# A change to a kernel

A Trainium2 kernel in Tile. Each change is traced through the code before it is run; then its result is given, and at the end why.

## The inputs

From the reference program:

~~~python
D_MODEL = 2048
BATCH = 1
SEQ = 512
DEPTH = 1
CHUNK = 64
D_MIX = D_MODEL
D_CONV = D_MIX // 2
CONV_GROUPS = 8
CONV_WIDTH = 3
D_GLA_V = D_MIX - D_CONV
GLA_HEADS = 4
GLA_DV = D_GLA_V // GLA_HEADS
GLA_DK = GLA_DV // 2
D_GLA_K = GLA_HEADS * GLA_DK
GATE_RANK = 16
GATE_NORMALIZER = 16.0
D_FF = 4 * D_MODEL
EPS = 1e-6
IN_SIZES = (D_CONV, D_CONV, D_CONV, D_GLA_K, D_GLA_K, D_GLA_V, D_GLA_V, GATE_RANK)
D_IN = sum(IN_SIZES)
kernel_name = "hymba_conv_gla_sqrelu_block"
_drawn_inputs = setup_inputs
def setup_inputs(seed: int = 0) -> dict:
    key = jax.random.key(seed)
    ks = jax.random.split(key, 14)
    f32 = jnp.float32
    nrm = lambda k, shape, s: jax.random.normal(k, shape, f32) * s
    gain = lambda k, shape: 1.0 + 0.02 * jax.random.normal(k, shape, f32)
    return {
        "x": jax.random.normal(ks[0], (BATCH, SEQ, D_MODEL), f32),
        "norm1_g": gain(ks[1], (DEPTH, D_MODEL)),
        "w_in": nrm(ks[2], (DEPTH, D_MODEL, D_IN), D_MODEL ** -0.5),
        "w_gate_up": nrm(ks[3], (DEPTH, GATE_RANK, D_GLA_K), GATE_RANK ** -0.5),
        "b_gate": nrm(ks[4], (DEPTH, D_GLA_K), 0.1),
        "conv_w": nrm(ks[5], (DEPTH, D_CONV, CONV_WIDTH), CONV_WIDTH ** -0.5),
        "conv_norm_g": gain(ks[6], (DEPTH, D_CONV)),
        "gla_norm_g": gain(ks[7], (DEPTH, GLA_DV)),
        "w_out": nrm(ks[8], (DEPTH, D_MIX, D_MODEL), D_MIX ** -0.5),
        "norm2_g": gain(ks[9], (DEPTH, D_MODEL)),
        "w_ff1": nrm(ks[10], (DEPTH, D_MODEL, D_FF), D_MODEL ** -0.5),
        "w_ff2": nrm(ks[11], (DEPTH, D_FF, D_MODEL), D_FF ** -0.5),
        "norm_f_g": gain(ks[12], (D_MODEL,)),
    }
def setup_inputs(seed=0):
    import zlib
    import numpy as np
    out = dict(_drawn_inputs(seed))
    spreads = {}
    factors = {'b_gate': 3.608,
     'conv_norm_g': 4.672,
     'gla_norm_g': 7.89,
     'norm2_g': 3.511,
     'norm_f_g': 2.913}
    for name, (base, spread) in spreads.items():
        noise = np.random.default_rng([zlib.crc32(name.encode()), seed]).standard_normal(out[name].shape)
        drawn = base * np.exp(spread * noise) if base else spread * noise
        out[name] = __import__('jax').numpy.asarray(drawn.astype(out[name].dtype))
    for name, factor in factors.items():
        out[name] = (out[name] * factor).astype(out[name].dtype)
    return out
~~~

## The kernel

This version passes the check below. Parts that the changes do not touch are left out, as marked.

~~~python
from contextlib import ExitStack
import concourse.bass as bass
import concourse.tile as tile
from concourse import mybir
from concourse.masks import make_identity
from concourse._compat import with_exitstack
F32 = mybir.dt.float32
F32R = mybir.dt.float32r
AF = mybir.ActivationFunctionType
ALU = mybir.AluOpType
PSUM = bass.MemoryType.PSUM
P = 128
SEQ = 512
D = 2048
NT = SEQ // P
KT = D // P
D_CONV = 1024
NG = 8
HEADS = 4
DK = 128
DV = 256
CHUNK = 64
NCHUNK = SEQ // CHUNK
RANK = 16
D_FF = 4 * D
EPS = 1e-6
UNIT = 1056
HALF = SEQ // 2
NPAIR = D_FF // (2 * P)
FORMS = (1, 5, 7, 3, 6, 2, 4)
RAWS = 4
ORDERS = ((1, 3, 2, 5, 7, 6, 4), (1, 6, 5, 3, 7, 2, 4))
NCB = 6
Q0, K0, V0, O0, A0 = 3072, 3584, 4096, 5120, 6144
@with_exitstack
def hymba_kernel(
    ctx, tc, x, x_t, w_low, w_v, w_pairs, w_feat, w_gate, conv_w, conv_g, g1, g2, gla_g, gf,
    w_out, w_out_tail, w_ff1, w_ff2, w_ff2_short, w_ff2_last, out,
):
    nc = tc.nc
    V, S, T, G = nc.vector, nc.scalar, nc.tensor, nc.gpsimd
    const = ctx.enter_context(tc.tile_pool(name="const", bufs=1))
    act = ctx.enter_context(tc.tile_pool(name="act", bufs=1))
    wp = ctx.enter_context(tc.tile_pool(name="wp", bufs=2))
    front = ctx.enter_context(ExitStack())
    ps = front.enter_context(tc.tile_pool(name="ps", bufs=1, space=PSUM))
    def bank(name, tag="mm"):
        return ps.tile([P, 512], F32, name=name, tag=tag, bufs={"mm": 4, "aux": 2, "one": 2}[tag])
    def const_tile(name, shape, dt=F32):
        return const.tile(shape, dt, name=name, tag=name)
    def unit(src, n, name, pieces=1, before=None):
        raw = wp.tile([P, UNIT], F32, name=f"raw_{name}", tag="raw", bufs=RAWS)
        hi = wp.tile([P, UNIT], F32R, name=f"hi_{name}", tag="hi", bufs=3)
        lo = wp.tile([P, UNIT], F32R, name=f"lo_{name}", tag="lo", bufs=3)
        m = n // pieces
        for p in range(pieces):
            c = slice(p * m, (p + 1) * m)
            if before:
                before(p)
            nc.sync.dma_start(raw[:, c], src[:, c])
            S.copy(hi[:, c], raw[:, c])
            V.tensor_tensor(out=lo[:, c], in0=raw[:, c], in1=hi[:, c].bitcast(F32), op=ALU.subtract)
        return hi, lo
    def mm3(dst, l, r, start, stop):
        T.matmul(dst, l[0], r[0], start=start, stop=False)
        T.matmul(dst, l[0], r[1], start=False, stop=False)
        T.matmul(dst, l[1], r[0], start=False, stop=stop)
    def slot(name, i, shape):
        return act.tile(shape, F32R, name=name, tag=f"s{i}")
    pair_tiles = {}
    def parts(name, kt):
        if kt % 2 == 0 or (name, kt // 2) not in pair_tiles:
            pair_tiles[name, kt // 2] = [
                slot(f"{name}{p}_{kt // 2}", kt // 2 + 8 * n, [P, 2, SEQ]) for n, p in enumerate("hl")
            ]
        return [t[:, kt % 2, :] for t in pair_tiles[name, kt // 2]]
    def split_scaled(src, g, name, kt):
        hi, lo = parts(name, kt)
        S.activation(hi, src, AF.Copy, scale=g)
        V.scalar_tensor_tensor(out=lo, in0=src, scalar=g, in1=hi.bitcast(F32), op0=ALU.mult, op1=ALU.subtract)
        return hi, lo
    def split(src, name, kt, into=None):
        hi, lo = into or parts(name, kt)
        S.copy(hi, src)
        V.tensor_tensor(out=lo, in0=src, in1=hi.bitcast(F32), op=ALU.subtract)
        return hi, lo
    def rsqrt_of(dst, a, pool, name):
        t = pool.tile(list(a.shape), F32, name=f"t_{name}", tag=f"rs_t{a.shape[1]}", bufs=1)
        if a.shape[1] == SEQ:
            S.activation(dst, a, AF.Abs_reciprocal_sqrt)
            for _ in range(2):
                S.activation(t, dst, AF.Square)
                V.scalar_tensor_tensor(out=t, in0=t, scalar=0.5, in1=a, op0=ALU.mult, op1=ALU.mult)
                V.scalar_tensor_tensor(out=dst, in0=t, scalar=1.5, in1=dst, op0=ALU.subtract, op1=ALU.mult)
            return
        S.activation(dst, a, AF.Sqrt)
        V.reciprocal(dst, dst)
        V.scalar_tensor_tensor(out=t, in0=dst, scalar=-0.5, in1=dst, op0=ALU.mult, op1=ALU.mult)
        V.tensor_tensor(out=t, in0=t, in1=a, op=ALU.mult)
        V.scalar_tensor_tensor(out=dst, in0=t, scalar=1.5, in1=dst, op0=ALU.add, op1=ALU.mult)
    def sum_parts(dst, w, hl):
        T.matmul(dst, w, hl[0], start=True, stop=False)
        T.matmul(dst, w, hl[1], start=False, stop=True)
    def mean_eps(a, ss, n):
        V.tensor_scalar(out=a, in0=ss, scalar1=1.0 / n, scalar2=EPS, op0=ALU.mult, op1=ALU.add)
    g1t = const_tile("g1t", [P, KT])
    nc.gpsimd.dma_start(g1t, g1)
    warm = const_tile("warm", [P, 1])
    V.memset(warm, 1.0)
    S.activation(warm, warm, AF.Copy, scale=warm)
    ident = const_tile("ident", [P, P])
    make_identity(nc, ident)
    g2t = const_tile("g2t", [P, KT])
    cgt = const_tile("cgt", [P, NG])
    cwt = const_tile("cwt", [P, 3 * NG])
    for t, s in ((g2t, g2), (cgt, conv_g), (cwt, conv_w)):
# ... lines 117 to 124 left out
    onesr = const_tile("onesr", [P, P], F32R)
# ... lines 126 to 130 left out
        base=0, channel_multiplier=1,
# ... lines 132 to 138 left out
    V.memset(block[CHUNK:, 1:2], 1.0 / 16.0)
    def feature_major(wsrc, src, name, hook=None):
        b = bank(f"fm_{name}")
        for kt in range(KT):
            if kt % 8 == 0:
                h, l = unit(wsrc[:, kt * P : (kt + 8) * P], 1024, f"{name}_{kt}")
            c = slice(kt % 8 * P, (kt % 8 + 1) * P)
            mm3(b, (h[:, c], l[:, c]), src[kt], kt == 0, kt == KT - 1)
            if hook:
                hook(kt)
        return b
    def token_major(src, wsrc, w0, nunit, ncol, ktu, name, put, hook=None, before=None, ready=()):
        bs = [bank(f"tm_{name}{i}") for i in range(NT)]
        last = nunit * ktu - 1
# ... lines 153 to 168 left out
    def load_quarters(src, i0, n, name):
        raws = []
        for q in range(4):
            raw = wp.tile([P, UNIT], F32, name=f"raw_{name}{q}", tag="raw", bufs=RAWS)
            nc.sync.dma_start(raw[:, :n], src[i0 + q])
            raws.append(raw[:, :n])
        return raws
    def split_w(src, n, name):
        hi = wp.tile([P, UNIT], F32R, name=f"hi_{name}", tag="hi", bufs=3)
        lo = wp.tile([P, UNIT], F32R, name=f"lo_{name}", tag="lo", bufs=3)
        S.copy(hi[:, :n], src)
        V.tensor_tensor(out=lo[:, :n], in0=src, in1=hi[:, :n].bitcast(F32), op=ALU.subtract)
        return hi, lo
    def plus(in0, in1, n, name, into=None):
        w = into
        if w is None:
            w = sums[-1].tile([P, 1024], F32, name=f"w_{name}", tag="w", bufs=2)[:, :n]
        V.tensor_tensor(out=w, in0=in0, in1=in1, op=ALU.add)
        return w
# ... lines 188 to 190 left out
        def parts_of(f):
            if f in (5, 6) and 1 not in w:
                w[1] = plus(b11, b12, n, f"{name}5")
                w["early"] = f == 6
            if f == 6:
                w[3] = plus(w[1], b21, n, f"{name}6", None if w["early"] else w[1])
            if f == 4:
                w[4] = plus(w[3], b22, n, f"{name}4", w[3])
            if f == 7:
                w[7] = plus(b11, b21, n, f"{name}7")
            v = {1: b12, 3: b21, 2: b22, 5: w.get(1), 6: w.get(3), 4: w.get(4), 7: w.get(7)}[f]
            return split_w(v, n, f"{name}{f}")
        return parts_of
    keep = front.enter_context(ExitStack())
    kp = keep.enter_context(tc.tile_pool(name="kp", bufs=1))
    kk = kp.tile([P, NT, 512], F32, name="kk", tag="kk")
    alow = kp.tile([P, NT, RANK], F32, name="alow", tag="alow")
    ss1 = kp.tile([P, NT, 2], F32, name="ss1", tag="ss1")
    a1 = kp.tile([P, NT], F32, name="a1", tag="a1")
    r1sq = kp.tile([P, NT], F32, name="r1sq", tag="r1sq")
    def along_free(dst, col, factor, name, pool):
        b = bank(f"{name}_ps", "one")
        d = None
        for i in range(NT + 1):
            if i:
                T.matmul(b[:, (i - 1) * P : i * P], onesg, d, start=True, stop=True)
            if i < NT:
                d = pool.tile([P, P], F32, name=f"{name}_d{i}", tag="diag", bufs=1)
                V.tensor_scalar_mul(d, ident, col[:, i : i + 1])
                yield
        S.activation(dst, b, AF.Copy, scale=factor)
    v_keep = [tc.dram_tile([P, NT, DV], F32, name=f"v_keep{h}") for h in range(HEADS)]
    og_keep = [tc.dram_tile([P, 2, SEQ], F32, name=f"og_keep{h}") for h in range(HEADS)]
    q_keep = [tc.dram_tile([P, 2, SEQ], F32, name=f"q_keep{h}") for h in range(HEADS // 2)]
    cb_keep = [tc.dram_tile([P, 2, SEQ], F32, name=f"cb_keep{h}") for h in range(NCB // 2)]
    u = []
    w_ready = []
    yt = [None] * KT
    banks_taken = [0]
    def next_bank(name):
        tag = ("mm", "mm", "mm", "mm", "aux", "aux", "one", "one")[banks_taken[0] % 8]
        banks_taken[0] += 1
        return bank(name, tag)
    with tc.tile_pool(name="mb", bufs=1) as mb:
        sums.append(mb)
        uforms = [{} for _ in range(KT // 2)]
        xp = [None] * (KT // 2)
        def x_pair(p):
            tag = ("b4", "b4", "w")[p % 3]
            xp[p] = mb.tile([P, 2, SEQ], F32, name=f"xt_{p}", tag=tag, bufs={"b4": 4, "w": 2}[tag])
            return xp[p]
        def load_u(p):
            part = x_pair(p)
            nc.sync.dma_start(part, x_t[:, 2 * p : 2 * p + 2, :])
            for m in range(2):
                S.activation(part[:, m, :], part[:, m, :], AF.Copy, scale=g1t[:, 2 * p + m : 2 * p + m + 1])
                u.append(parts("u", 2 * p + m))
            hi, lo = pair_tiles["u", p]
            S.copy(hi, part)
            V.tensor_tensor(out=lo, in0=part, in1=hi.bitcast(F32), op=ALU.subtract)
        def load_first(kt):
            part = (xp[kt // 2] if kt % 2 else x_pair(kt // 2))[:, kt % 2, :]
            nc.sync.dma_start(part, x_t[:, kt, :])
            S.activation(part, part, AF.Copy, scale=g1t[:, kt : kt + 1])
            u.append(split(part, "u", kt))
        def u_forms(p):
            b = xp[p].rearrange("p a (b c) -> p (a b) c", b=2)
            t75, t63 = (
                mb.tile([P, 2, HALF], F32, name=f"uf{n}_{p}", tag=("q", "t", "x", "v")[p % 2 * 2 + n]) for n in range(2)
# ... lines 260 to 265 left out
            hi, lo = (mb.tile([P, 4, HALF], F32R, name=f"U{q}{p}", tag=f"U{q}{p}") for q in "hl")
# ... lines 267 to 303 left out
        def norm1():
            for i in range(NT):
                for c in range(2):
                    xi = mb.tile([P, D // 2], F32, name=f"x_{i}{c}", tag="b4", bufs=4)
                    nc.gpsimd.dma_start(xi, x[i * P : (i + 1) * P, c * (D // 2) : (c + 1) * (D // 2)])
                    S.activation(xi, xi, AF.Square, accum_out=ss1[:, i, c : c + 1])
                    yield
            V.tensor_reduce(out=a1, in_=ss1, op=ALU.add, axis=mybir.AxisListType.X)
            mean_eps(a1, a1, D)
            rsqrt_of(r1, a1, mb, "r1")
            V.tensor_tensor(out=r1sq, in0=r1, in1=r1, op=ALU.mult)
            yield from along_free(r1b, r1, float(P), "r1b", mb)
        steps1 = norm1()
        def project_v(n):
            dst = {f: next_bank(f"v_{n}{f}") for f in ORDERS[1]}
            had = {}
            def value(f, name, in1, kind):
                t = mb.tile([P, 2, HALF], F32, name=f"{name}_{n}", tag=name)
                V.tensor_tensor(out=t, in0=dst[f].rearrange("p (a b) -> p a b", a=2), in1=in1, op=kind)
                had[name] = t
            def block(f, q, in1, kind):
                t = mb.tile([P, 2, HALF], F32, name=f"c{q}_{n}", tag="b4", bufs=4)
                V.tensor_tensor(out=t, in0=dst[f].rearrange("p (a b) -> p a b", a=2), in1=in1, op=kind)
                nc.gpsimd.dma_start(v_keep[2 * n + q % 2][:, q // 2 * 2 : q // 2 * 2 + 2, :], t)
            for grp in range(2):
                forms = block_forms(w_v, 4 * (2 * n + grp), 1024, f"v{n}{grp}")
                for f in ORDERS[grp]:
# ... lines 331 to 345 left out
                    if f == 1:
                        had["q"] = mb.tile([P, 2, HALF], F32, name=f"q_{n}", tag="q")
# ... lines 348 to 363 left out
        for _ in steps1:
            pass
        def feature_pair(g, name):
            forms = block_forms(w_pairs, 4 * g, 1024, name)
            def product(f, dst, start):
                hi, lo = forms(f)
                for p in range(KT // 2):
                    c = slice(p * P, (p + 1) * P)
                    sh, sl = uforms[p][f]
                    for m, (l, r) in enumerate(((hi, sh), (hi, sl), (lo, sh))):
                        T.matmul(
                            dst[:, :HALF], l[:, c], r, start=start and p == m == 0,
                            stop=p == KT // 2 - 1 and m == 2, skip_group_check=True,
                        )
            def half(tag):
                return mb.tile([P, HALF], F32, name=f"{tag}_{name}", tag=tag)
            ba, bc, bd, bb, be = (next_bank(f"{k}_{name}") for k in "acdbe")
            y = mb.tile([P, 2, SEQ], F32, name=f"y_{name}", tag="b4", bufs=4)
            product(1, ba, True)
            q1 = half("q")
            S.copy(q1, ba[:, :HALF])
            product(5, bc, True)
            q5 = half("x")
            S.copy(q5, bc[:, :HALF])
            product(7, bd, True)
            product(3, bc, False)
            product(6, bb, True)
            u_ = half("t")
            V.tensor_tensor(out=u_, in0=bb[:, :HALF], in1=q1, op=ALU.subtract)
            v_ = half("v")
            V.tensor_tensor(out=v_, in0=bd[:, :HALF], in1=u_, op=ALU.add)
            V.tensor_tensor(out=y[:, 0, :HALF], in0=bc[:, :HALF], in1=u_, op=ALU.add)
            V.tensor_tensor(out=y[:, 0, HALF:], in0=q5, in1=v_, op=ALU.add)
            product(2, ba, False)
            product(4, be, True)
            S.copy(y[:, 1, :HALF], ba[:, :HALF])
            V.tensor_tensor(out=y[:, 1, HALF:], in0=be[:, :HALF], in1=v_, op=ALU.subtract)
            return y
        for g in range(HEADS):
            y = feature_pair(g, f"og{g}")
            V.tensor_tensor(
                out=y, in0=y, in1=r1b.rearrange("p (a b) -> p a b", a=1).to_broadcast([P, 2, SEQ]), op=ALU.mult
            )
            S.activation(y, y, AF.Silu)
            nc.gpsimd.dma_start(og_keep[g], y)
        for g in range(2):
            nc.gpsimd.dma_start(q_keep[g], feature_pair(HEADS + g, f"q{g}"))
        for g in range(NCB // 2):
            nc.gpsimd.dma_start(cb_keep[g], feature_pair(HEADS + 2 + g, f"cb{g}"))
    with tc.tile_pool(name="mix", bufs=1, reuse_waits="tile") as mix:
        def wide(name, tag, bufs=1):
            return mix.tile([P, NT, 512], F32, name=name, tag=tag, bufs=bufs)
        r1sb = mix.tile([P, SEQ], F32, name="r1sb", tag="r1sb")
        eab = mix.tile([P, SEQ], F32, name="eab", tag="eab")
        graw = mix.tile([96, 512], F32, name="graw", tag="cv")
        g3 = mix.tile([96, 512], F32R, name="g3", tag="ca")
        kd = [kk, wide("kk_odd", "kk2")]
        al3 = mix.tile([P, NT, 96], F32R, name="al3", tag="al3")
        alt = mix.tile([96, SEQ], F32R, name="alt", tag="up")
        dec_ps = bank("dec", "one")
        dec = mix.tile([P, HEADS * NCHUNK], F32, name="dec_s", tag="dec_s")
        def gate_alt():
            b = bank("altr", "aux")
            for i in range(NT):
                T.transpose(b[:96, i * P : (i + 1) * P], al3[:, i, :].bitcast(F32), ident)
            S.copy(alt, b[:96, :])
        mag = wide("mag", "og0")
        ls = wide("ls", "og1")
        def gate_in(i):
            b = bank(f"lg_{i}", "aux")
            T.matmul(b, alt[:, i * P : (i + 1) * P], g3, start=True, stop=True)
            S.activation(mag[:, i, :], b, AF.Abs)
            V.tensor_scalar_min(ls[:, i, :], b, 0.0)
        def gate_log():
            S.activation(mag, mag, AF.Exp, scale=-1.0)
            S.activation(mag, mag, AF.Ln, bias=1.0)
            V.tensor_tensor(out=ls, in0=ls, in1=mag, op=ALU.subtract)
        def gate_decay(i):
            hl = [mix.tile([P, 512], F32R, name=f"ls{p}_{i}", tag=f"{'hc'[i % 2]}{p}") for p in "hl"]
# ... lines 443 to 445 left out
            t = mix.tile([P, 512], F32, name=f"ge_{i}", tag="ha")
# ... lines 447 to 462 left out
        def load_head(h):
            vv = mix.tile([P, NT, DV], F32, name=f"vv_{h}", tag="vv", bufs=3)
            nc.gpsimd.dma_start(vv, v_keep[h])
            qt = mix.tile([P, SEQ], F32, name=f"q_{h}", tag="q", bufs=3)
            nc.gpsimd.dma_start(qt, q_keep[h // 2][:, h % 2, :])
            vq[h] = vv, qt
        og = []
        def gate_setup():
# ... lines 471 to 486 left out
            )
        def gates():
            yield from (None,) * 10
            gate_setup()
            yield from (None,) * 6
            gate_alt()
            yield from along_free(eab, a1, float(P) * EPS, "eab", mix)
            V.tensor_copy(g3, graw)
            V.tensor_tensor(out=g3[32:64], in0=graw[32:64], in1=g3[32:64].bitcast(F32), op=ALU.subtract)
            yield from (None,) * 3
            for i in range(NT):
                gate_in(i)
                yield
            gate_log()
            yield from (None,) * 20
            for i in range(NT):
                gate_decay(i)
                yield from (None,) * 4
            og.extend(wide(f"og_{n}", f"og{n}") for n in range(2))
            for h in range(HEADS):
                nc.gpsimd.dma_start(og[h // 2][:, h % 2 * 2 : h % 2 * 2 + 2, :], og_keep[h])
        def gla(h):
            state = [None]
            o = [bank(f"o_{h}{d}", "aux") for d in range(2)]
            if h + 2 < HEADS:
                load_head(h + 2)
            vv, qt = vq[h]
            for c in range(NCHUNK):
                i = c // 2
                kv = bank(f"kv_{c}{h}", "one")
                T.matmul(
                    kv[:, :DV], kd[c % 2][:, i, h * DK : (h + 1) * DK], vv[:, i, :],
                    start=True, stop=True,
                )
                st = mix.tile([P, DV], F32, name=f"st_{c}{h}", tag="st", bufs=4)
                if c == 0:
                    V.tensor_copy(st, kv[:, :DV])
                else:
                    V.scalar_tensor_tensor(
                        out=st, in0=state[0], scalar=dec[:, h * NCHUNK + c : h * NCHUNK + c + 1],
                        in1=kv[:, :DV], op0=ALU.mult, op1=ALU.add,
                    )
                state[0] = st
                yield from (None,) * 4
                t = slice(c * CHUNK, (c + 1) * CHUNK)
                for d in range(2):
                    T.matmul(
                        o[d][:, t], st[:, d * P : (d + 1) * P], qt[:, t], start=True, stop=True,
                        skip_group_check=True,
                    )
            sq = [mix.tile([P, SEQ], F32, name=f"osq_{h}{d}", tag=f"hs{d}") for d in range(2)]
            for d in range(2):
                S.activation(sq[d], o[d], AF.Square)
            V.tensor_tensor(out=sq[0], in0=sq[0], in1=sq[1], op=ALU.add)
            hl = [mix.tile([P, SEQ], F32R, name=f"os{p}_{h}", tag=f"h{p}") for p in "hl"]
            split(sq[0], None, None, hl)
            yield from (None,) * 8
            m = bank(f"om_{h}", "one")
            sum_parts(m, onesr, hl)
            a = mix.tile([P, SEQ], F32, name=f"oa_{h}", tag="ha")
            V.scalar_tensor_tensor(out=a, in0=m, scalar=0.5 / DK, in1=eab, op0=ALU.mult, op1=ALU.add)
            rs = mix.tile([P, SEQ], F32, name=f"ors_{h}", tag="hs1")
            rsqrt_of(rs, a, mix, f"o{h}")
            for d in range(2):
                k = 2 * h + d
                g = og[k // 4][:, k % 4, :]
                t = mix.tile([P, SEQ], F32, name=f"oy_{k}", tag="hs0")
                V.scalar_tensor_tensor(
                    out=t, in0=o[d], scalar=glag[:, d : d + 1], in1=rs, op0=ALU.mult, op1=ALU.mult
                )
                V.tensor_tensor(out=g, in0=t, in1=g, op=ALU.mult)
            yield
        yraw = []
        def conv(j, hook, hook_last):
            if j % 4 == 0:
                yraw.append(wide(f"y_{j}", "yr", bufs=2))
            if j < NCB:
                cb = mix.tile([P, SEQ], F32, name=f"cb_{j}", tag="cb", bufs=2)
                nc.gpsimd.dma_start(cb, cb_keep[j // 2][:, j % 2, :])
            n = 2 * j + max(0, j - NCB)
            b = feature_major(w_feat[n], u, f"cc{j}", hook)
            cc = mix.tile([P, SEQ], F32, name=f"cc_{j}", tag="cc")
            V.tensor_tensor(out=cc, in0=b, in1=r1sb, op=ALU.mult)
            b = feature_major(w_feat[n + 1], u, f"ch{j}", hook)
            up = mix.tile([P, SEQ + 2], F32, name=f"up_{j}", tag="up")
            V.memset(up[:, 0:2], 0.0)
            V.tensor_tensor(out=up[:, 2:], in0=b, in1=cc, op=ALU.mult)
            cv = mix.tile([P, SEQ], F32, name=f"cv_{j}", tag="cv")
            w = lambda k: cwt[:, 3 * j + k : 3 * j + k + 1]
            S.activation(cv, up[:, 0:SEQ], AF.Copy, scale=w(0))
            for k in (1, 2):
                V.scalar_tensor_tensor(
                    out=cv, in0=up[:, k : k + SEQ], scalar=w(k), in1=cv, op0=ALU.mult, op1=ALU.add
                )
            if j >= NCB:
                cb = feature_major(w_feat[n + 2], u, f"cb{j}", hook_last)
            V.tensor_tensor(out=cv, in0=cb, in1=cv, op=ALU.mult)
            sq = mix.tile([P, SEQ], F32, name=f"csq_{j}", tag="cc")
            S.activation(sq, cv, AF.Square)
            hl = [mix.tile([P, SEQ], F32R, name=f"cs{p}_{j}", tag=f"c{p}") for p in "hl"]
            split(sq, None, None, hl)
            def norm():
                m = bank(f"cm_{j}", "one")
                sum_parts(m, onesr, hl)
                a = mix.tile([P, SEQ], F32, name=f"ca_{j}", tag="ca")
                V.tensor_tensor(out=a, in0=m, in1=eab, op=ALU.add)
                rs = mix.tile([P, SEQ], F32, name=f"crs_{j}", tag="up")
                rsqrt_of(rs, a, mix, f"c{j}")
                V.scalar_tensor_tensor(
                    out=yraw[j // 4][:, j % 4, :], in0=cv, scalar=cgt[:, j : j + 1], in1=rs,
                    op0=ALU.mult, op1=ALU.mult,
                )
            return norm
        def y_conv(j):
            yt[8 + j] = split(yraw[j // 4][:, j % 4, :], "y", 8 + j)
        def y_last(kt):
            if kt < 8:
                yt[kt] = split(og[kt // 4][:, kt % 4, :], "y", kt)
            elif kt < 15:
                y_conv(kt - 8)
            if kt in (5, 9):
                w_ready.append(unit(w_out[len(w_ready)], 1024, f"ready{kt}"))
        def all_steps():
            yield from gates()
            for h in range(HEADS):
                yield from gla(h)
                yield from (None,) * 6
        steps = all_steps()
        norm = None
        for j in range(NG):
            calls = [0]
            def hook(kt):
                if calls[0] == 18 and norm:
                    norm()
                calls[0] += 1
                next(steps, None)
            norm = conv(j, hook, y_last if j == NG - 1 else hook)
            if j == NG - 2:
                for _ in steps:
                    pass
        norm()
        y_conv(NG - 1)
    keep.close()
    a_keep = [tc.dram_tile([7, P, 4, HALF], F32, name=f"a_keep{q}") for q in range(8)]
    a_parts = {q: [tc.dram_tile([4, P, 4, HALF], F32R, name=f"a_{e}{q}") for e in "hl"] for q in range(0, 8, 2)}
    a_last = tc.dram_tile([2, P, 4, HALF], F32, name="a_last")
    c_keep = [[tc.dram_tile([P, 2, HALF], F32, name=f"c_keep{n}{q}") for q in range(4)] for n in range(4)]
    sums.append(ctx.enter_context(tc.tile_pool(name="wt", bufs=1, reuse_waits="tile")))
    hf = ctx.enter_context(tc.tile_pool(name="hf", bufs=1))
    late = ExitStack()
    res = late.enter_context(tc.tile_pool(name="res", bufs=1))
    chunks = [slice(0, 512), slice(512, 1024), slice(1024, 1536), slice(1536, 1792), slice(1792, 2048)]
    xs = [
        [res.tile([P, c.stop - c.start], F32, name=f"xr_{n}{i}", tag=f"x{n}{i}") for i in range(NT)]
        for n, c in enumerate(chunks)
    ]
    for n, c in enumerate(chunks):
        for i in range(NT):
            nc.gpsimd.dma_start(xs[n][i], x[i * P : (i + 1) * P, c])
    ss2 = const_tile("ss2", [P, NT, 5])
    r2 = const_tile("r2", [P, NT])
    wide_forms = {}
    hforms = [{} for _ in range(KT // 2)]
    PLACES = {7: 0, 5: 1, 3: 2, 1: 3, 6: 5, 2: 6, 4: 7}
    def h_pair(p, pool):
        h = pool.tile([P, 8, HALF], F32, name=f"h_{p}", tag="h", bufs=1)
# ... lines 653 to 665 left out
        V.tensor_tensor(out=h[:, 5, :], in0=h[:, 3, :], in1=h[:, 1, :], op=ALU.subtract)
        V.tensor_tensor(out=h[:, 2, :], in0=h[:, 6, :], in1=h[:, 5, :], op=ALU.subtract)
        if p < 4:
            if p == 0:
                for n, f in enumerate(FORMS):
                    wide_forms[f] = [
                        hf.tile([P, 4, HALF], F32R, name=f"S{q}{f}", tag=f"h{2 * n + m}") for m, q in enumerate("hl")
# ... lines 673 to 678 left out
        for e, (a, b) in enumerate(((0, 4), (5, 8))):
            hi, lo = (
                act.tile([P, 4, HALF], F32R, name=f"S{q}{p}{e}", tag=f"s{2 * (p - 4) + e + 8 * m}")
# ... lines 682 to 690 left out
    with tc.tile_pool(name="n2", bufs=1) as n2:
        def out_chunk(n, wsrc, w0, nunit, ncol, ktu, hook, ready=()):
            def put(i, b):
                xc = xs[n][i]
                V.tensor_tensor(out=xc, in0=b[:, :ncol], in1=xc, op=ALU.add)
                sq = bank(f"sq2_{n}{i}", "one")
                S.activation(sq[:, :ncol], xc, AF.Square, accum_out=ss2[:, i, n : n + 1])
                for c in range(chunks[n].start, chunks[n].stop, HALF):
                    keep_x = c_keep[c % 1024 // HALF][i // 2 * 2 + c // 1024]
                    nc.gpsimd.dma_start(keep_x[:, i % 2, :], xc[:, c - chunks[n].start :][:, :HALF])
            token_major(yt, wsrc, w0, nunit, ncol, ktu, f"op{n}", put, hook, None, ready)
        def pairs_at(at):
            return lambda j: [h_pair(p, n2) for p in at.get(j, ())]
# ... lines 704 to 712 left out
        a2 = n2.tile([P, NT], F32, name="a2", tag="a2")
        V.tensor_reduce(out=a2, in_=ss2, op=ALU.add, axis=mybir.AxisListType.X)
# ... lines 715 to 717 left out
        V.tensor_tensor(out=r2, in0=r2, in1=a2, op=ALU.mult)
        V.tensor_tensor(out=r2, in0=r2, in1=r2, op=ALU.mult)
    late.close()
    front.close()
    fb = ctx.enter_context(tc.tile_pool(name="fb", bufs=1, space=PSUM, reuse_waits="tile"))
    def fbank(name):
        return fb.tile([P, 512], F32, name=name, tag="fb", bufs=8)
    stage = ctx.enter_context(tc.tile_pool(name="stage", bufs=1, reuse_waits="tile"))
    PLACE = {1: 0, 2: 1, 4: 2, 7: 3, 5: 4, 6: 5, 3: 6}
    first = [(hf, f"h{n}") for n in range(14)]
    second = [(act, f"s{k + 8 * m}") for e in range(2) for k in range(e, 8, 2) for m in range(2)]
    def in_slot(slot, name, dt=F32R):
        return slot[0].tile([P, 4, HALF], dt, name=name, tag=slot[1])
    aforms = {}
    raw_forms = {}
    def form_load(blk, grp, k):
        f = ORDERS[grp][k]
        if grp == 0 and PLACE[f] > 2:
            aforms[blk, 0, f] = [in_slot(first[2 * k + e], f"a{'hl'[e]}{blk}0{f}") for e in range(2)]
            for dst, src in zip(aforms[blk, 0, f], a_parts[2 * blk]):
                nc.gpsimd.dma_start(dst, src[PLACE[f] - 3])
            return
        m = 2 if (blk, grp) == (3, 1) else 4
        name = f"st_{blk}{grp}{f}"
        raw = stage.tile([P, 4, HALF], F32, name=name, tag="st", bufs=4)
        nc.gpsimd.dma_start(raw[:, :m, :], a_keep[2 * blk + grp][PLACE[f]][:, :m, :])
        raw_forms[blk, grp, k] = raw
    def form_split(blk, grp, k):
        f = ORDERS[grp][k]
        raw = raw_forms[blk, grp, k]
# ... lines 748 to 755 left out
        V.tensor_tensor(out=lo[:, :m, :], in0=raw[:, :m, :], in1=hi[:, :m, :].bitcast(F32), op=ALU.subtract)
        aforms[blk, grp, f] = hi, lo
    AGENDA_FIRST = (
# ... lines 759 to 761 left out
    AGENDA = (
# ... lines 763 to 771 left out
        for p, _, what, g, k in sorted(todo, key=lambda t: t[:2]):
            agenda.setdefault((8 * blk - 2 + p // 7, p % 7), []).append((what, blk, g, k))
    def on_agenda(*key):
        for what, *args in agenda.get(key, ()):
            what(*args)
    with tc.tile_pool(name="f1", bufs=1, reuse_waits="tile") as f1:
        for g in range(NPAIR):
            forms = block_forms(w_ff1, 4 * g, 1024, f"f1_{g}") if g else first_forms
            def product(f, dst, start, pairs=range(8)):
                if g or f not in ready:
                    ready[f] = forms(f)
# ... lines 783 to 794 left out
            def half(name, bufs=2):
                return f1.tile([P, HALF], F32, name=f"{name}_{g}", tag=name, bufs=bufs)
            ba, bc, bd, bb, be = (fbank(f"f1{k}_{g}") for k in "acdbe")
            y = f1.tile([P, 8, HALF], F32, name=f"y_{g}", tag="y", bufs=2)
# ... lines 799 to 843 left out
            hi = stage.tile([P, 4, HALF], F32R, name=f"yh_{g}", tag="st", bufs=4)
# ... lines 845 to 850 left out
    with tc.tile_pool(name="ff", bufs=1, reuse_waits="tile") as ff:
        def product2(blk, grp, f, m, dst, hi, lo):
            ah, al = aforms[blk, grp, f]
            for k in range(m):
                c = slice(k * HALF, (k + 1) * HALF)
                for i in range(2):
                    t = slice(i * P, (i + 1) * P)
                    d = dst[:, i * HALF : (i + 1) * HALF]
                    for e, (l, r) in enumerate(((ah, hi), (ah, lo), (al, hi))):
                        T.matmul(
                            d, l[:, k, t], r[:, c], start=grp == k == i == e == 0,
                            stop=grp == 1 and k == m - 1 and e == 2, skip_group_check=True,
                        )
        def evict(blk, n, f, dst, had):
            p = dst[f].rearrange("p (a b) -> p a b", a=2)
            def value(name, in0, in1, kind, bufs):
                t = ff.tile([P, 2, HALF], F32, name=f"{name}_{blk}{n}", tag=name[0], bufs=bufs)
                V.tensor_tensor(out=t, in0=in0, in1=in1, op=kind)
                return t
            def block(q, in0, in1, kind):
                t = value(f"c{q}", in0, in1, kind, 4)
                for i in range(2):
                    k = q // 2 * 2 + i
                    S.activation(t[:, i, :], t[:, i, :], AF.Copy, scale=r2[:, k : k + 1])
                nc.gpsimd.dma_start(c_keep[n][q], t, accum_op=ALU.add)
            if f == 1:
                had["q"] = ff.tile([P, 2, HALF], F32, name=f"q_{blk}{n}", tag="q", bufs=1)
# ... lines 878 to 892 left out
        def load_x(n):
            for i in range(NT):
                for c in range(2):
                    nc.gpsimd.dma_start(x3t[i][c][:, n, :], c_keep[n][i // 2 * 2 + c][:, i % 2, :])
# ... lines 897 to 919 left out
        slots = first + second[:7]
        taken = [0]
        def next_slot(name):
            taken[0] += 1
            return in_slot(slots[taken[0] - 1], name)
        def pair_split(src, name):
            hi, lo = next_slot(f"{name}h"), next_slot(f"{name}l")
            S.copy(hi, src)
            V.tensor_tensor(out=lo, in0=src, in1=hi.bitcast(F32), op=ALU.subtract)
            return hi, lo
        w2 = {}
        def last_weights(n):
            for j in range(2):
                raw = wp.tile([P, UNIT], F32, name=f"raw_e{n}{j}", tag="raw", bufs=RAWS)
                nc.sync.dma_start(raw[:, :1024], w_ff2_last[2 * n + j])
                hi, lo = pair_split(raw[:, :1024].rearrange("p (a b) -> p a b", a=4), f"w{n}{j}")
                for e in range(2):
                    w2[n, 2 * j + e] = [t[:, 2 * e : 2 * e + 2, :].rearrange("p a b -> p (a b)") for t in (hi, lo)]
# ... lines 938 to 941 left out
        for g in range(2):
            raw = stage.tile([P, 4, HALF], F32, name=f"st_e{g}", tag="st", bufs=4)
# ... lines 944 to 949 left out
        gft = [stage.tile([P, 4, HALF], F32, name=f"gft{c}", tag="st", bufs=4) for c in range(2)]
# ... lines 951 to 954 left out
        ss3 = ff.tile([P, NT, 4], F32, name="ss3", tag="ss3")
        def flat(t, n):
            return t[n // 2][:, 2 * (n % 2) : 2 * (n % 2) + 2, :].rearrange("p a b -> p (a b)")
        for i in range(NT):
# ... lines 959 to 961 left out
            for n in order:
# ... lines 963 to 969 left out
                sq = ff.tile([P, 2, HALF], F32, name=f"sq3_{n}{i}", tag="c", bufs=4)
# ... lines 971 to 973 left out
            a3 = ff.tile([P, 1], F32, name=f"a3_{i}", tag="a3", bufs=2)
            r3 = ff.tile([P, 1], F32, name=f"r3_{i}", tag="r3", bufs=2)
# ... lines 976 to 982 left out
            V.scalar_tensor_tensor(
                out=x3[3], in0=x3[3], scalar=r3, in1=flat(gft, 3), op0=ALU.mult, op1=ALU.mult
            )
            for n in (2, 0, 3, 1):
                nc.sync.dma_start(out[t, cs[n]], x3[n])
def laid_out(inputs):
    import numpy as np
    get = lambda n: np.ascontiguousarray(inputs[n])
    def units(w, ktu, ncol):
        k, n = w.shape
        w = w.reshape(k // (P * ktu), ktu, P, n // ncol, ncol).transpose(3, 0, 2, 1, 4)
        return np.ascontiguousarray(w).reshape(-1, P, ktu * ncol)
    w = get("w_in")[0]
    t0 = np.concatenate([w[:, A0:], w[:, K0:V0]], axis=1)
    feat = []
    for j in range(NG):
        for base in (D_CONV, 2 * D_CONV) + (0,) * (j >= NCB):
            feat.append(w[:, base + j * P : base + (j + 1) * P])
    wo = np.concatenate([get("w_out")[0][1024:], get("w_out")[0][:1024]])
    ff2 = get("w_ff2")[0]
    def quarters(w, m):
        w = w.reshape(m, 2, P, 2, 4, HALF).transpose(4, 1, 3, 2, 0, 5).reshape(4, 4, P, m * HALF)
        return w[:, [1, 0, 2, 3]]
    f2 = np.stack([quarters(ff2[1024 * q : 1024 * (q + 1)], 4) for q in range(7)])
    f2_full = np.concatenate([f2[:6].reshape(3, 2, 4, 4, P, 1024).transpose(0, 2, 1, 3, 4, 5).reshape(-1, P, 1024),
                              f2[6].reshape(-1, P, 1024)])
    def feature_pairs(w):
        n = w.shape[1] // (2 * P)
        w = w.reshape(8, 2, P, n, 2, P).transpose(3, 1, 4, 2, 0, 5).reshape(n, 4, P, 8 * P)
        return np.ascontiguousarray(w[:, [1, 0, 2, 3]]).reshape(4 * n, P, 8 * P)
    wv = w[:, V0:O0].reshape(2, 4, 2, P, 2, 2, HALF).transpose(4, 0, 2, 5, 3, 1, 6).reshape(4, 4, P, 4 * HALF)
    return {
        "x": get("x")[0],
        "x_t": get("x")[0].T.reshape(KT, P, SEQ).transpose(1, 0, 2),
        "w_low": units(t0, 4, 264),
        "w_v": np.ascontiguousarray(wv[:, [1, 0, 2, 3]]).reshape(-1, P, 4 * HALF),
        "w_pairs": feature_pairs(np.concatenate([w[:, O0:A0], w[:, Q0:K0], w[:, : NCB * P]], axis=1)),
        "w_feat": units(np.concatenate(feat, axis=1), 16, 128),
        "w_gate": np.concatenate([get("w_gate_up")[0], get("b_gate")], axis=0),
        "conv_w": get("conv_w")[0].reshape(NG, P, 3).transpose(1, 0, 2).reshape(P, 3 * NG),
        "conv_g": get("conv_norm_g")[0].reshape(NG, P).T,
        "g1": get("norm1_g")[0].reshape(KT, P).T,
        "g2": get("norm2_g")[0].reshape(KT, P).T,
        "gla_g": get("gla_norm_g")[0].reshape(2, P).T,
        "gf": get("norm_f_g")[None],
        "w_out": units(wo[:, :1536], 2, 512),
        "w_out_tail": units(wo[:, 1536:], 4, HALF),
        "w_ff1": feature_pairs(get("w_ff1")[0]),
        "w_ff2": f2_full,
        "w_ff2_short": quarters(ff2[7168:7680], 2).reshape(-1, P, 512),
        "w_ff2_last": units(ff2[7680:], 2, 512),
    }
def build(nc, shapes):
    args = [nc.dram_tensor(f"in_{n}", s, F32, kind="ExternalInput").ap() for n, s in shapes.items()]
    args.append(nc.dram_tensor("out_0", (SEQ, D), F32, kind="ExternalOutput").ap())
    with tile.TileContext(nc) as tc:
        hymba_kernel(tc, *args)
def kernel(**inputs):
    import numpy as np
    import concourse.bacc as bacc
    from concourse.bass_utils import run_bass_kernel_spmd
    arrays = {n: np.ascontiguousarray(a) for n, a in laid_out(inputs).items()}
    nc = bacc.Bacc("TRN2", target_bir_lowering=False, num_devices=1, dynamic_dma_scratch_size=8192)
    build(nc, {n: a.shape for n, a in arrays.items()})
    r = run_bass_kernel_spmd(nc, [{f"in_{n}": a for n, a in arrays.items()}], core_ids=[0])
    return r.results[0]["out_0"][None]
~~~

## The check

Each version is built for the chip and then run in the instruction-level simulator with its race detector on. The run must end, and the outputs must be finite and agree with the reference within bounds. A version can fail by a data race, a semaphore race, a deadlock, NaN or inf, wrong values, a read of memory that it has not written, or a refusal by the build. The simulator fills memory that was never written with NaN and refuses most reads of bytes that still belong to an earlier tile. Tile gives a tile its slot at its first write; tiles of one tag take their slots in the order in which the code first writes them, while other ready work may be reordered; a deadlock over slots is found when the kernel is built.

## Change 1, to the kernel above

~~~diff
--- before.py
+++ after.py
@@ -30,7 +30,7 @@
 FORMS = (1, 5, 7, 3, 6, 2, 4)
 RAWS = 4
 ORDERS = ((1, 3, 2, 5, 7, 6, 4), (1, 6, 5, 3, 7, 2, 4))
-NCB = 6
+NPRE = 2
 Q0, K0, V0, O0, A0 = 3072, 3584, 4096, 5120, 6144
 @with_exitstack
 def hymba_kernel(
@@ -88,10 +88,9 @@
         t = pool.tile(list(a.shape), F32, name=f"t_{name}", tag=f"rs_t{a.shape[1]}", bufs=1)
         if a.shape[1] == SEQ:
             S.activation(dst, a, AF.Abs_reciprocal_sqrt)
-            for _ in range(2):
-                S.activation(t, dst, AF.Square)
-                V.scalar_tensor_tensor(out=t, in0=t, scalar=0.5, in1=a, op0=ALU.mult, op1=ALU.mult)
-                V.scalar_tensor_tensor(out=dst, in0=t, scalar=1.5, in1=dst, op0=ALU.subtract, op1=ALU.mult)
+            S.activation(t, dst, AF.Square)
+            V.scalar_tensor_tensor(out=t, in0=t, scalar=-0.5, in1=a, op0=ALU.mult, op1=ALU.mult)
+            V.scalar_tensor_tensor(out=dst, in0=t, scalar=1.5, in1=dst, op0=ALU.add, op1=ALU.mult)
             return
         S.activation(dst, a, AF.Sqrt)
         V.reciprocal(dst, dst)
@@ -222,7 +221,8 @@
     v_keep = [tc.dram_tile([P, NT, DV], F32, name=f"v_keep{h}") for h in range(HEADS)]
     og_keep = [tc.dram_tile([P, 2, SEQ], F32, name=f"og_keep{h}") for h in range(HEADS)]
     q_keep = [tc.dram_tile([P, 2, SEQ], F32, name=f"q_keep{h}") for h in range(HEADS // 2)]
-    cb_keep = [tc.dram_tile([P, 2, SEQ], F32, name=f"cb_keep{h}") for h in range(NCB // 2)]
+    cb_keep = [tc.dram_tile([P, 2, SEQ], F32, name=f"cb_keep{h}") for h in range(NG // 2)]
+    ch_keep = [[tc.dram_tile([P, 2, SEQ], F32, name=f"{n}_keep{h}") for h in range(NPRE // 2)] for n in ("cc", "ch")]
     u = []
     w_ready = []
     yt = [None] * KT
@@ -399,27 +399,36 @@
             S.copy(y[:, 1, :HALF], ba[:, :HALF])
             V.tensor_tensor(out=y[:, 1, HALF:], in0=be[:, :HALF], in1=v_, op=ALU.subtract)
             return y
-        for g in range(HEADS):
-            y = feature_pair(g, f"og{g}")
+        def times_r1(y):
             V.tensor_tensor(
                 out=y, in0=y, in1=r1b.rearrange("p (a b) -> p a b", a=1).to_broadcast([P, 2, SEQ]), op=ALU.mult
             )
+        for g in range(HEADS):
+            y = feature_pair(g, f"og{g}")
+            times_r1(y)
             S.activation(y, y, AF.Silu)
             nc.gpsimd.dma_start(og_keep[g], y)
-        for g in range(2):
-            nc.gpsimd.dma_start(q_keep[g], feature_pair(HEADS + g, f"q{g}"))
-        for g in range(NCB // 2):
-            nc.gpsimd.dma_start(cb_keep[g], feature_pair(HEADS + 2 + g, f"cb{g}"))
+        g0 = HEADS
+        for n in range(2):
+            for g in range(NPRE // 2):
+                y = feature_pair(g0, f"c{'ch'[n]}{g}")
+                times_r1(y)
+                nc.gpsimd.dma_start(ch_keep[n][g], y)
+                g0 += 1
+        for keep_to in (*q_keep, *cb_keep):
+            nc.gpsimd.dma_start(keep_to, feature_pair(g0, f"p{g0}"))
+            g0 += 1
     with tc.tile_pool(name="mix", bufs=1, reuse_waits="tile") as mix:
         def wide(name, tag, bufs=1):
             return mix.tile([P, NT, 512], F32, name=name, tag=tag, bufs=bufs)
         r1sb = mix.tile([P, SEQ], F32, name="r1sb", tag="r1sb")
         eab = mix.tile([P, SEQ], F32, name="eab", tag="eab")
-        graw = mix.tile([96, 512], F32, name="graw", tag="cv")
-        g3 = mix.tile([96, 512], F32R, name="g3", tag="ca")
+        temps = wide("temps", "yr", 2)
+        graw = temps[:96, 0, :]
+        g3 = temps[:96, 1, :].bitcast(F32R)
         kd = [kk, wide("kk_odd", "kk2")]
         al3 = mix.tile([P, NT, 96], F32R, name="al3", tag="al3")
-        alt = mix.tile([96, SEQ], F32R, name="alt", tag="up")
+        alt = temps[:96, 2, :].bitcast(F32R)
         dec_ps = bank("dec", "one")
         dec = mix.tile([P, HEADS * NCHUNK], F32, name="dec_s", tag="dec_s")
         def gate_alt():
@@ -557,20 +566,31 @@
                 V.tensor_tensor(out=g, in0=t, in1=g, op=ALU.mult)
             yield
         yraw = []
-        def conv(j, hook, hook_last):
+        def conv(j, hook, hook_last, before_last):
             if j % 4 == 0:
                 yraw.append(wide(f"y_{j}", "yr", bufs=2))
-            if j < NCB:
-                cb = mix.tile([P, SEQ], F32, name=f"cb_{j}", tag="cb", bufs=2)
-                nc.gpsimd.dma_start(cb, cb_keep[j // 2][:, j % 2, :])
-            n = 2 * j + max(0, j - NCB)
-            b = feature_major(w_feat[n], u, f"cc{j}", hook)
-            cc = mix.tile([P, SEQ], F32, name=f"cc_{j}", tag="cc")
-            V.tensor_tensor(out=cc, in0=b, in1=r1sb, op=ALU.mult)
-            b = feature_major(w_feat[n + 1], u, f"ch{j}", hook)
-            up = mix.tile([P, SEQ + 2], F32, name=f"up_{j}", tag="up")
-            V.memset(up[:, 0:2], 0.0)
+            cb = mix.tile([P, SEQ], F32, name=f"cb_{j}", tag="cb", bufs=2)
+            nc.gpsimd.dma_start(cb, cb_keep[j // 2][:, j % 2, :])
+            def tiles():
+                cc = mix.tile([P, SEQ], F32, name=f"cc_{j}", tag="hs0" if j < NPRE else "cc")
+                up = mix.tile([P, SEQ + 2], F32, name=f"up_{j}", tag="up")
+                V.memset(up[:, 0:2], 0.0)
+                return cc, up
+            if j < NPRE:
+                cc, up = tiles()
+                nc.gpsimd.dma_start(cc, ch_keep[0][j // 2][:, j % 2, :])
+                nc.gpsimd.dma_start(up[:, 2:], ch_keep[1][j // 2][:, j % 2, :])
+                yield from (None,) * 8
+                b = up[:, 2:]
+            else:
+                n = 2 * (j - NPRE)
+                b = feature_major(w_feat[n], u, f"cc{j}", hook)
+                cc, up = tiles()
+                V.tensor_tensor(out=cc, in0=b, in1=r1sb, op=ALU.mult)
+                before_last()
+                b = feature_major(w_feat[n + 1], u, f"ch{j}", hook_last)
             V.tensor_tensor(out=up[:, 2:], in0=b, in1=cc, op=ALU.mult)
+            yield
             cv = mix.tile([P, SEQ], F32, name=f"cv_{j}", tag="cv")
             w = lambda k: cwt[:, 3 * j + k : 3 * j + k + 1]
             S.activation(cv, up[:, 0:SEQ], AF.Copy, scale=w(0))
@@ -578,25 +598,25 @@
                 V.scalar_tensor_tensor(
                     out=cv, in0=up[:, k : k + SEQ], scalar=w(k), in1=cv, op0=ALU.mult, op1=ALU.add
                 )
-            if j >= NCB:
-                cb = feature_major(w_feat[n + 2], u, f"cb{j}", hook_last)
+                yield
             V.tensor_tensor(out=cv, in0=cb, in1=cv, op=ALU.mult)
-            sq = mix.tile([P, SEQ], F32, name=f"csq_{j}", tag="cc")
+            sq = mix.tile([P, SEQ], F32, name=f"csq_{j}", tag="hs1" if j < NPRE else "cc")
             S.activation(sq, cv, AF.Square)
             hl = [mix.tile([P, SEQ], F32R, name=f"cs{p}_{j}", tag=f"c{p}") for p in "hl"]
+            yield
             split(sq, None, None, hl)
-            def norm():
-                m = bank(f"cm_{j}", "one")
-                sum_parts(m, onesr, hl)
-                a = mix.tile([P, SEQ], F32, name=f"ca_{j}", tag="ca")
-                V.tensor_tensor(out=a, in0=m, in1=eab, op=ALU.add)
-                rs = mix.tile([P, SEQ], F32, name=f"crs_{j}", tag="up")
-                rsqrt_of(rs, a, mix, f"c{j}")
-                V.scalar_tensor_tensor(
-                    out=yraw[j // 4][:, j % 4, :], in0=cv, scalar=cgt[:, j : j + 1], in1=rs,
-                    op0=ALU.mult, op1=ALU.mult,
-                )
-            return norm
+            yield from (None,) * 8
+            m = bank(f"cm_{j}", "one")
+            sum_parts(m, onesr, hl)
+            a = mix.tile([P, SEQ], F32, name=f"ca_{j}", tag="ca")
+            V.tensor_tensor(out=a, in0=m, in1=eab, op=ALU.add)
+            rs = mix.tile([P, SEQ], F32, name=f"crs_{j}", tag="up")
+            rsqrt_of(rs, a, mix, f"c{j}")
+            V.scalar_tensor_tensor(
+                out=yraw[j // 4][:, j % 4, :], in0=cv, scalar=cgt[:, j : j + 1], in1=rs,
+                op0=ALU.mult, op1=ALU.mult,
+            )
+            yield
         def y_conv(j):
             yt[8 + j] = split(yraw[j // 4][:, j % 4, :], "y", 8 + j)
         def y_last(kt):
@@ -606,25 +626,38 @@
                 y_conv(kt - 8)
             if kt in (5, 9):
                 w_ready.append(unit(w_out[len(w_ready)], 1024, f"ready{kt}"))
+        def in_turn(*gens):
+            for g in gens:
+                yield from g
         def all_steps():
-            yield from gates()
+            ahead = in_turn(*(conv(j, None, None, None) for j in range(NPRE)))
+            for _ in gates():
+                next(ahead, None)
+                yield
+            yield from ahead
             for h in range(HEADS):
                 yield from gla(h)
                 yield from (None,) * 6
         steps = all_steps()
-        norm = None
-        for j in range(NG):
-            calls = [0]
-            def hook(kt):
-                if calls[0] == 18 and norm:
-                    norm()
-                calls[0] += 1
+        rest = [iter(())]
+        calls = [0]
+        def hook(kt):
+            calls[0] += 1
+            next(steps, None)
+            if calls[0] % 2:
                 next(steps, None)
-            norm = conv(j, hook, y_last if j == NG - 1 else hook)
-            if j == NG - 2:
-                for _ in steps:
+            next(rest[0], None)
+        def flush():
+            for g in (steps, rest[0]):
+                for _ in g:
                     pass
-        norm()
+        for j in range(NPRE, NG):
+            last = j == NG - 1
+            g = conv(j, hook, y_last if last else hook, flush if last else lambda: None)
+            next(g)
+            rest[0] = g
+        for _ in rest[0]:
+            pass
         y_conv(NG - 1)
     keep.close()
     a_keep = [tc.dram_tile([7, P, 4, HALF], F32, name=f"a_keep{q}") for q in range(8)]
@@ -995,9 +1028,10 @@
     w = get("w_in")[0]
     t0 = np.concatenate([w[:, A0:], w[:, K0:V0]], axis=1)
     feat = []
-    for j in range(NG):
-        for base in (D_CONV, 2 * D_CONV) + (0,) * (j >= NCB):
+    for j in range(NPRE, NG):
+        for base in (D_CONV, 2 * D_CONV):
             feat.append(w[:, base + j * P : base + (j + 1) * P])
+    pairs = [w[:, O0:A0], *(w[:, c : c + NPRE * P] for c in (D_CONV, 2 * D_CONV)), w[:, Q0:K0], w[:, : NG * P]]
     wo = np.concatenate([get("w_out")[0][1024:], get("w_out")[0][:1024]])
     ff2 = get("w_ff2")[0]
     def quarters(w, m):
@@ -1016,7 +1050,7 @@
         "x_t": get("x")[0].T.reshape(KT, P, SEQ).transpose(1, 0, 2),
         "w_low": units(t0, 4, 264),
         "w_v": np.ascontiguousarray(wv[:, [1, 0, 2, 3]]).reshape(-1, P, 4 * HALF),
-        "w_pairs": feature_pairs(np.concatenate([w[:, O0:A0], w[:, Q0:K0], w[:, : NCB * P]], axis=1)),
+        "w_pairs": feature_pairs(np.concatenate(pairs, axis=1)),
         "w_feat": units(np.concatenate(feat, axis=1), 16, 128),
         "w_gate": np.concatenate([get("w_gate_up")[0], get("b_gate")], axis=0),
         "conv_w": get("conv_w")[0].reshape(NG, P, 3).transpose(1, 0, 2).reshape(P, 3 * NG),
~~~

### Trace

1. The diff, hunk by hunk.
- `NCB = 6` becomes `NPRE = 2`.
- `rsqrt_of`, SEQ branch: one Newton step instead of two, with signs changed. Touches `t`, `dst`.
- `cb_keep` grows to 4 DRAM tiles. New `ch_keep[0..1][0]`.
- mb phase: `times_r1` is factored out. Pairs run og, cc, ch, q, cb, with cc and ch scaled by `r1b`.
- `graw`, `g3`, `alt` become views of `temps`, tag "yr", bufs 2. `g3` and `alt` are F32R bitcasts.
- `conv` becomes a generator. For j<2 it loads cc and ch from DRAM and uses tags "hs0" and "hs1".
- Scheduling: `ahead` is interleaved with `gates()`, with a new `hook`, `rest` and `flush`.
- `laid_out`: `feat` and `pairs` are reordered.

2. Newton step. t = y²; t = −0.5·t·a; dst = (t+1.5)·y. This is the standard step. The old step gave (0.5ay²−1.5)·y, a negated result that the second pass restored. One step squares the table error. The Trainium skill does not say how accurate `Abs_reciprocal_sqrt` is. No sign fault.

3. Layout. `pairs` has 1024+256+256+512+1024 = 3072 columns, so 12 pairs: og 0–3, cc 4, ch 5, q 6–7, cb 8–11. The code starts at `g0 = HEADS` = 4, runs cc at 4 and ch at 5, then `q_keep` at 6–7 and `cb_keep` at 8–11. `feat` holds 12 units and `n = 2 * (j - NPRE)` runs 0..10, with n+1 up to 11. Scale: the old product was b·(b·r1sb). The new j<2 product carries `r1b` twice, which matches if `r1sb` is r1². Its writer is left out (gate_setup). Indices agree.

4. Hook arithmetic. Odd calls advance `steps` twice and even calls once, so call k leaves ⌈1.5k⌉ steps. Each conv has 16+16 calls. `gates()` yields: 10 empty; `gate_setup` at step 11; six yields 11–16; step 17 `gate_alt`; `along_free` yields at 17–20. At step 21 come the `eab` write and the `g3` writes. `gate_in` runs at 24–27, `gate_log` at 28, `gate_decay` at 48, 52, 56, 60, and the og loads at 64. Each step also advances `ahead` once.

5. Does any read move ahead of its writer? `conv(0)` has yields 1–8 after its DMAs, then 9, 10–11, 12, and 13–20 after `split`. At next 21 it reads `eab`. In `for _ in gates(): next(ahead, None)` the gate part of step 21 is traced first, so `S.activation(dst, b, AF.Copy, scale=factor)` precedes that read. `conv(1)` occupies nexts 22–42. `conv(2)` reads `r1sb` after call 16, step 24, later than `gate_setup` at 11. Both reads have their writers traced first.

6. Tag "yr", two slots, three kinds of tile now. The main loop calls `next(g)` for j=2 first, and `yraw` is appended at step 1 by `conv(0)`. `temps` is first written by step 17 at the latest (`S.copy(alt, b[:96, :])`). y_0 is first written at step 21. The last reads of `temps` are the `gate_in` matmuls at 24–27. y_4 is first written in conv 4's tail, during conv 5, long after that. It takes the slot of `temps`, and no cycle forms. y_0 is read in `y_last`, and y_4's column 3 is written before `y_conv(7)`.

7. Tag "up", one slot. up_0 is written at step 1 and last read at step 11. crs_0 is written and read at 21. up_1 gets its memset at step 22 and is last read in next 32 (DMA yields 22–29, mult 30, taps 31–32). `conv(2)` calls `tiles()` after call 16, at step 24: `V.memset(up[:, 0:2], 0.0)` first-writes up_2. Code order of first writes is therefore up_1 (22), up_2 (24), crs_1 (42).

8. Does that order close a cycle? up_2 needs up_1's release, which needs up_1's reads (traced later, movable ahead), cv_1 after cv_0's release at 21, and cc_1 on "hs0". All of these can proceed. crs_1 needs up_2's release, which comes after up_2's uses: the mult after call 32 (step 48), which writes it, then in conv 2's tail the read by `S.activation(cv, up[:, 0:SEQ], AF.Copy, scale=w(0))`. That instruction is the first write of cv_2, tag "cv", one slot. cv_2 needs cv_1's release. The last read of cv_1 is `out=yraw[...], in0=cv, ..., in1=rs`, which needs crs_1 written.

9. The cycle: crs_1 waits for the "up" slot held by up_2. up_2 is released only after cv_2 is written. cv_2 waits for the "cv" slot held by cv_1, and cv_1 is released only after a read that needs crs_1. The order within a tag is fixed by the code, so reordering cannot break this. Recount of when crs_1 is written: `conv(0)` has 8+1+2+1+8+1 = 21 yields, so `conv(1)`'s norm runs at next 42, call 28. up_2's memset comes after call 16. The cycle holds on every schedule, and a slot deadlock is found at build.

10. Later convs, briefly. For j≥3, `rest[0]` advances once per call. Conv 2's tail has 2+1+8 yields, so its norm runs at call 12 of conv 3, before `tiles()` at call 16. The order crs_2, up_3 and csq_2, cc_3 on "cc" is sound. Only the overlap of `ahead` with conv 2 breaks.

11. F32R views of `temps`. `temps` is an F32 tile. `g3` and `alt` are written through `.bitcast(F32R)` views by `V.tensor_copy(g3, graw)` and `S.copy(alt, ...)`, and read as F32R by the `gate_in` matmul. Writer and reader dtypes agree with the old tiles. Partitions 32–64 of `graw` and `g3` start in the same quadrant. `graw`'s writer is left out (gate_setup). The Trainium skill does not say whether an F32R view of an F32 tile is refused, so a refusal is possible but not shown.

12. Remaining tags and space. "hs0" and "hs1" are used by cc_0, cc_1, csq_0, csq_1 up to step 33, and `gla` starts at step 64 or later. Tags "ch" and "cl" are shared with `gate_decay` for odd i, partly left out. PSUM "one" has two slots: eab_ps is written at 18–21 and read at 21, then cm_0; dec_ps takes a slot only in `gate_decay`. No new SBUF tag is added and sizes are unchanged. In-place `up[:, 2:]` mult has identical in and out ranges.

13. Weighing. The slot cycle of steps 7–9 on "up" and "cv" follows from printed lines and is certain. It is met at build, before any run, so questions of accuracy in step 2 are never reached. A refusal of the bitcast views (step 11) could come earlier but is only possible. The forecast is a deadlock found when the kernel is built.

Verdict before the run: it deadlocks (chance of passing: 5 in 100).

### Result

The version deadlocked.

~~~text
DeadlockException: Deadlock detected!
Tile og_1_4846 (needed by I-4849, InstDMACopy from kernel.py::516) is waiting for a slot of tag 'og1' of pool 'mix' (bufs=1); all of that tag's slots are held by ls_4463.
Tile vv_3_5083 (needed by I-5084, InstDMACopy from kernel.py::474) is waiting for a slot of tag 'vv' of pool 'mix' (bufs=3); all of that tag's slots are held by vv_0_4511, vv_1_4515, vv_2_4853.
Tile q_3_5085 (needed by I-5086, InstDMACopy from kernel.py::476) is waiting for a slot of tag 'q' of pool 'mix' (bufs=3); all of that tag's slots are held by q_0_4513, q_1_4517, q_2_4855.
Tile yh_4_5873 (needed by I-5875, InstTensorCopy from kernel.py::84) is waiting for a slot of tag 's4' of pool 'act' (bufs=1); all of that tag's slots are held by uh_4_427.
Tile cb_4_5008 (needed by I-5009, InstDMACopy from kernel.py::573) is waiting for a slot of tag 'cb' of pool 'mix' (bufs=2); all of that tag's slots are held by cb_2_4464, cb_3_4737.
Tile cv_2_4749 (needed by I-4750, InstActivation from kernel.py::596) is waiting for a slot of tag 'cv' of pool 'mix' (bufs=1); all of that tag's slots are held by cv_1_4658.
Tile crs_1_4701 (needed by I-4703, InstActivation from kernel.py::90) is waiting for a slot of tag 'up' of pool 'mix' (bufs=1); all of that tag's slots are held by up_2_4617.
Tile fm_cc5_5242 (needed by I-5249, InstMatmult from kernel.py::65) is waiting for a slot of tag 'mm' of pool 'ps' (bufs=4); all of that tag's slots are held by fm_cc3_4739, fm_cc4_5010, fm_ch3_4904, fm_ch4_5137.
Tile hi_ch5_8_5415 (needed by I-5418, InstTensorCopy from kernel.py::61) is waiting for a slot of tag 'hi' of pool 'wp' (bufs=3); all of that tag's slots are held by hi_cc5_0_5244, hi_cc5_8_5302, hi_ch5_0_5367.
Tile raw_ch6_8_5642 (needed by I-5645, InstDMACopy from kernel.py::60) is waiting for a slot of tag 'raw' of pool 'wp' (bufs=4); all of that tag's slots are held by raw_cc6_0_5471, raw_cc6_8_5529, raw_ch5_8_5414, raw_ch6_0_5594.
[cut]
~~~

## Trying a fix

Steps 7–9 found it: `crs_1_4701` waits for `up_2_4617`, and `cv_2_4749` for `cv_1_4658`. The cut list's other entries are likely knock-on waits. `crs_0` and `crs_1` need a slot conv 2 never takes; "hs1" suits, free after `split` and already sized.

~~~diff
--- before.py
+++ after.py
@@ -611,5 +611,5 @@
             a = mix.tile([P, SEQ], F32, name=f"ca_{j}", tag="ca")
             V.tensor_tensor(out=a, in0=m, in1=eab, op=ALU.add)
-            rs = mix.tile([P, SEQ], F32, name=f"crs_{j}", tag="up")
+            rs = mix.tile([P, SEQ], F32, name=f"crs_{j}", tag="hs1" if j < NPRE else "up")
             rsqrt_of(rs, a, mix, f"c{j}")
             V.scalar_tensor_tensor(
~~~

Tag "up" now runs up_1, up_2, crs_2, and up_2 waits only for conv 1's taps. Tag "hs1" runs csq_0, crs_0, csq_1, crs_1, finished at step 42, before the decay at 48; no tag grows. Tag "ch" is tighter: `gate_decay(3)` follows cs_2, whose release needs cm_2 after kv_00 in "one", which should proceed. Left-out gate lines, the F32R views and single-Newton accuracy remain the risks; a pass is still likely. Chance of passing: 77 in 100.

The patched version was refused by the build.

~~~text
DOES NOT COMPILE: [INTERNAL_ERROR] [NCC_INLA001] Unhandled exception with message: === BIR verification failed ===
Reason: Instruction output is consumed by FP32r matmult I-4613 but is not rounded to FP32r
Instruction: I-4508
Opcode: DMACopy
Instruction Source: (DMACopy: I-4508)Source Kernel "kernel:"File "kernel.py",line 483
Output index: 0
Argument AP:
Access Pattern: [[2048,17],[1,512]]
Offset: 0
Memory Location: {temps_4457}@SB<0,133856>(128x8192)#Internal DebugInfo: <temps_4457||[128, 4, 512]>
[cut]
~~~

### A second try, on top of the first

The first fault is gone: no slot deadlock is reported, and a refusal that it hid now shows. DMA I-4508 writes 17 partitions by 512 elements at offset 0 of `temps_4457`. That is plane 0, which is `graw`. FP32r matmul I-4613 is likely `gate_in`'s, reading `g3` (plane 1) and `alt` (plane 2). The planes do not overlap, so the verifier evidently judges `temps` as one location, and the unrounded DMA spoils it; the message is cut after that. The change set this off by making all three views of one F32 tile. The repair must keep raw values out of the tile that the matmul reads. `rounded`, an F32R tile, takes `g3` and `alt`; `graw` keeps a tile alone. Both fit "yr", the change's own place.

~~~diff
--- before.py
+++ after.py
@@ -424,10 +424,10 @@
         r1sb = mix.tile([P, SEQ], F32, name="r1sb", tag="r1sb")
         eab = mix.tile([P, SEQ], F32, name="eab", tag="eab")
-        temps = wide("temps", "yr", 2)
-        graw = temps[:96, 0, :]
-        g3 = temps[:96, 1, :].bitcast(F32R)
+        graw = wide("graw", "yr", 2)[:96, 0, :]
+        rounded = mix.tile([P, 2, 512], F32R, name="rounded", tag="yr", bufs=2)
+        g3 = rounded[:96, 0, :]
         kd = [kk, wide("kk_odd", "kk2")]
         al3 = mix.tile([P, NT, 96], F32R, name="al3", tag="al3")
-        alt = temps[:96, 2, :].bitcast(F32R)
+        alt = rounded[:96, 1, :]
         dec_ps = bank("dec", "one")
         dec = mix.tile([P, HEADS * NCHUNK], F32, name="dec_s", tag="dec_s")
~~~

Printed writes into `rounded` come from `S.copy`, `V.tensor_copy` and the subtract, all with F32R output, as in the old separate tiles. Tag "yr" then holds graw, rounded, y_0, y_4 in two slots. graw's last printed reads precede y_0's write in step 21, and rounded's reads end at step 27, long before y_4, so no cycle forms and space is unchanged. Left-out `gate_setup` lines and the accuracy of one Newton step remain untested. Chance of passing: 83 in 100.

The patched version passed the check.

The run confirms that the patched version builds and passes, though it was not run on a chip. The two patches cure both faults and keep the change's overlap. In exchange, `y_0` no longer has a free "yr" slot and waits for `graw`'s last read. Whether separate tiles suffice without the F32R dtype was not run; the message's offset 0 places the DMA in `graw`'s plane, though the line that issues it is left out. By the printed lines the matmul's operands were written as F32R before the second patch too: that patch changes no value and only moves the raw values out of their tile, as the build asks. The first try says that `crs_0` needs another slot as well; only `crs_1` did, since `crs_0` comes before `up_1` in "up" and closed no cycle.

## Why change 1 failed

The deciding rule of the deadlock is Tile's, stated with the check: tiles of one tag are first written in code order, so a single slot can go to a tile that an earlier chain must outwait. A memset counts as such a write. In the original kernel `norm()` ran at `calls[0] == 18` and the memset stood after the second `feature_major`, so each `crs` tile preceded the next `up` tile.

The second rule is the build's, as the message puts it: an instruction's output that is consumed by an FP32r matmul must be rounded to FP32r. The runs suggest that it is applied to a whole tile, since a write to another plane was refused. In the original kernel `graw`, `g3` and `alt` were three tiles, the last two F32R, so no raw write fell into a tile that the matmul read.

On a chip. The build stops while the instructions are being ordered, so no program exists and nothing reaches a chip.

The trace in hindsight. The forecast was right. Steps 7–9 decided it, and the counts 22, 24 and 42 hold.

Two slips changed nothing. Step 4 says that each conv has 16+16 calls, which holds for convs 2 to 6 alone: convs 0 and 1 call no hook, and conv 7 calls `hook` 16 times, as its second `feature_major` takes `y_last`. Step 12 says "up to step 33": csq_1 is written at 33 and read by `split` at 34, still well before `gla` at 64.

Steps 3 and 5 placed the writer of `r1sb` in `gate_setup`, and step 11 that of `graw`; those lines are left out.

Step 11 rightly left a refusal open, but looked at the wrong thing: it compared dtypes view by view, and the build objected to an unrounded DMA into the shared tile. Step 13 let such a refusal come earlier; it came only after the deadlock was gone.

The single Newton step of step 2 stays in the patched version, so it meets the check's bounds.

To carry over. When generators that share single-slot tags are newly interleaved, list the first writes of each tag by step number, memsets included. Check that in such a tag no tile's release depends, directly or through other tags, on a later tile of the same tag. When tiles are merged into views of one, check that no unrounded write enters a tile that an FP32r matmul reads.
